# Block 0 attention cut to one key tile, key/value clearing removed, and early memory-weight loads and packing reordered

A Trainium2 kernel in raw Bass, reviewed for correctness before it was run.

## The reference

~~~python
import math
import jax, jax.numpy as jnp
from jax import lax
import numpy as np
D_MODEL = 1024
BATCH = 1
SEQ = 1024
DEPTH = 1
MEM_LEN = 256
EPS = 1e-6
NEG = -1e30
MAX_POS_OFFSET = 4096
MLA_HEADS = 4
MLA_NOPE = 64
MLA_ROPE = 32
MLA_V = 64
MLA_Q_RANK = 192
MLA_KV_RANK = 128
MLA_OUT = MLA_HEADS * MLA_V
ROPE_THETA = 10000.0
LRU_WIDTH = 512
LRU_BLOCKS = 8
LRU_BLOCK = LRU_WIDTH // LRU_BLOCKS
CONV_W = 4
LRU_C = 8.0
DIFF_HEADS = 4
DIFF_DK = 32
DIFF_DV = 2 * DIFF_DK
DIFF_QK = DIFF_HEADS * 2 * DIFF_DK
DIFF_OUT = DIFF_HEADS * DIFF_DV
MIX_WIDTH = MLA_OUT + LRU_WIDTH + DIFF_OUT
IN_SPLITS = (
    MLA_Q_RANK,
    MLA_Q_RANK + MLA_KV_RANK,
    MLA_Q_RANK + MLA_KV_RANK + MLA_ROPE,
    MLA_Q_RANK + MLA_KV_RANK + MLA_ROPE + LRU_WIDTH,
    MLA_Q_RANK + MLA_KV_RANK + MLA_ROPE + 2 * LRU_WIDTH,
    MLA_Q_RANK + MLA_KV_RANK + MLA_ROPE + 2 * LRU_WIDTH + DIFF_QK,
    MLA_Q_RANK + MLA_KV_RANK + MLA_ROPE + 2 * LRU_WIDTH + 2 * DIFF_QK,
)
IN_WIDTH = MLA_Q_RANK + MLA_KV_RANK + MLA_ROPE + 2 * LRU_WIDTH + 2 * DIFF_QK + DIFF_OUT
N_BUCKETS = 32
MAX_DIST = 128
CROSS_HEADS = 4
CROSS_DH = D_MODEL // CROSS_HEADS
PEER_HEADS = 8
PEER_NKEYS = 128
PEER_EXPERTS = PEER_NKEYS * PEER_NKEYS
PEER_TOPK = 16
PEER_DQ = 128
Q_BLOCK = 128
TOKEN_BLOCK = 128
kernel_name = 'hybrid_mla_rglru_diffattn_peer'
def rmsnorm(x, g):
    x32 = x.astype(jnp.float32)
    y = x32 * lax.rsqrt(jnp.mean(x32 * x32, axis=-1, keepdims=True) + EPS)
    return (y * g.astype(jnp.float32)).astype(x.dtype)
def rope(x, pos):
    r = x.shape[-1]
    inv = ROPE_THETA ** (-jnp.arange(0, r, 2, dtype=jnp.float32) / r)
    ang = pos.astype(jnp.float32)[..., None] * inv
    if x.ndim == 4:
        ang = ang[:, :, None, :]
    cos, sin = jnp.cos(ang), jnp.sin(ang)
    x32 = x.astype(jnp.float32)
    x1, x2 = x32[..., : r // 2], x32[..., r // 2:]
    return jnp.concatenate([x1 * cos - x2 * sin, x1 * sin + x2 * cos], axis=-1).astype(x.dtype)
def t5_bucket(rel):
    n = jnp.maximum(-rel, 0)
    max_exact = N_BUCKETS // 2
    large = max_exact + (jnp.log(jnp.maximum(n, 1).astype(jnp.float32) / max_exact)
                         / math.log(MAX_DIST / max_exact) * (N_BUCKETS - max_exact)).astype(jnp.int32)
    large = jnp.minimum(large, N_BUCKETS - 1)
    return jnp.where(n < max_exact, n, large)
def causal_depthwise_conv(x, w, b):
    s = x.shape[1]
    xp = jnp.pad(x, ((0, 0), (CONV_W - 1, 0), (0, 0)))
    y = b
    for k in range(CONV_W):
        y = y + xp[:, k:k + s] * w[k]
    return y
def _linear_combine(c1, c2):
    a1, b1 = c1
    a2, b2 = c2
    return a1 * a2, a2 * b1 + b2
def rg_lru_branch(x_in, gate_in, conv_w, conv_b, w_a, b_a, w_x, b_x, lam):
    b, s, _ = x_in.shape
    xc = causal_depthwise_conv(x_in, conv_w, conv_b)
    xb = xc.reshape(b, s, LRU_BLOCKS, LRU_BLOCK)
    r = jax.nn.sigmoid(jnp.einsum('bsgi,gij->bsgj', xb, w_a) + b_a).reshape(b, s, LRU_WIDTH)
    i = jax.nn.sigmoid(jnp.einsum('bsgi,gij->bsgj', xb, w_x) + b_x).reshape(b, s, LRU_WIDTH)
    log_a = -LRU_C * r.astype(jnp.float32) * jax.nn.softplus(-lam.astype(jnp.float32))
    a = jnp.exp(log_a)
    u = jnp.sqrt(-jnp.expm1(2.0 * log_a)) * (i * xc).astype(jnp.float32)
    _, h = lax.associative_scan(_linear_combine, (a, u), axis=1)
    return h.astype(x_in.dtype) * jax.nn.gelu(gate_in, approximate=False)
def causal_block_attention(q_nope, q_rope, k_nope, k_rope, v_mla, q_d, k_d, v_d, positions, rel_bias, lam):
    b, s = positions.shape
    n_blocks = s // Q_BLOCK
    k_idx = jnp.arange(s)
    mla_scale = 1.0 / math.sqrt(MLA_NOPE + MLA_ROPE)
    diff_scale = 1.0 / math.sqrt(DIFF_DK)
    def one_block(blk):
        start = blk * Q_BLOCK
        sl = lambda t: lax.dynamic_slice_in_dim(t, start, Q_BLOCK, axis=1)
        q_idx = start + jnp.arange(Q_BLOCK)
        mask = k_idx[None, :] <= q_idx[:, None]
        s1 = (jnp.einsum('bqhd,bkhd->bhqk', sl(q_nope), k_nope)
              + jnp.einsum('bqhr,bkr->bhqk', sl(q_rope), k_rope)).astype(jnp.float32) * mla_scale
        p1 = jax.nn.softmax(jnp.where(mask, s1, NEG), axis=-1).astype(v_mla.dtype)
        o_mla = jnp.einsum('bhqk,bkhd->bqhd', p1, v_mla)
        rel = positions[:, None, :] - sl(positions)[:, :, None]
        bias = jnp.moveaxis(rel_bias[t5_bucket(rel)], -1, 1).astype(jnp.float32)
        s2 = jnp.einsum('bqhcd,bkhcd->bhcqk', sl(q_d), k_d).astype(jnp.float32) * diff_scale + bias[:, :, None]
        p2 = jax.nn.softmax(jnp.where(mask, s2, NEG), axis=-1)
        w = (p2[:, :, 0] - lam * p2[:, :, 1]).astype(v_d.dtype)
        o_diff = jnp.einsum('bhqk,bkhd->bqhd', w, v_d)
        return o_mla, o_diff
    o_mla, o_diff = lax.map(one_block, jnp.arange(n_blocks))
    o_mla = jnp.moveaxis(o_mla, 0, 1).reshape(b, s, MLA_HEADS, MLA_V)
    o_diff = jnp.moveaxis(o_diff, 0, 1).reshape(b, s, DIFF_HEADS, DIFF_DV)
    return o_mla, o_diff
def hybrid_mixer(h, positions, rel_bias, layer_idx, w_in, q_norm, w_uq, kv_norm, w_ukv,
                 conv_w, conv_b, w_a, b_a, w_x, b_x, lru_lambda, diff_lambda, diff_norm,
                 out_norm_mla, out_norm_lru, w_out):
    b, s, _ = h.shape
    c_q, c_kv, k_r, x_lru, g_lru, q_d, k_d, v_d = jnp.split(h @ w_in, IN_SPLITS, axis=-1)
    q = (rmsnorm(c_q, q_norm) @ w_uq).reshape(b, s, MLA_HEADS, MLA_NOPE + MLA_ROPE)
    q_nope, q_rope = q[..., :MLA_NOPE], rope(q[..., MLA_NOPE:], positions)
    kv = (rmsnorm(c_kv, kv_norm) @ w_ukv).reshape(b, s, MLA_HEADS, MLA_NOPE + MLA_V)
    k_nope, v_mla = kv[..., :MLA_NOPE], kv[..., MLA_NOPE:]
    k_rope = rope(k_r, positions)
    q_d = q_d.reshape(b, s, DIFF_HEADS, 2, DIFF_DK)
    k_d = k_d.reshape(b, s, DIFF_HEADS, 2, DIFF_DK)
    v_d = v_d.reshape(b, s, DIFF_HEADS, DIFF_DV)
    lam_init = 0.8 - 0.6 * math.exp(-0.3 * layer_idx)
    dl = diff_lambda.astype(jnp.float32)
    lam = jnp.exp(jnp.sum(dl[0] * dl[1])) - jnp.exp(jnp.sum(dl[2] * dl[3])) + lam_init
    o_mla, o_diff = causal_block_attention(q_nope, q_rope, k_nope, k_rope, v_mla,
                                           q_d, k_d, v_d, positions, rel_bias, lam)
    o_diff = (rmsnorm(o_diff, diff_norm) * (1.0 - lam_init)).reshape(b, s, DIFF_OUT)
    o_mla = rmsnorm(o_mla.reshape(b, s, MLA_OUT), out_norm_mla)
    o_lru = rmsnorm(rg_lru_branch(x_lru, g_lru, conv_w, conv_b, w_a, b_a, w_x, b_x, lru_lambda), out_norm_lru)
    y = jnp.concatenate([o_mla, o_lru, o_diff], axis=-1)
    return y @ w_out
def memory_cross_attention(h, mem_n, w_cq, w_ckv, w_co):
    b, s, d = h.shape
    m = mem_n.shape[1]
    q = (h @ w_cq).reshape(b, s, CROSS_HEADS, CROSS_DH)
    k, v = jnp.split(mem_n @ w_ckv, 2, axis=-1)
    k = k.reshape(b, m, CROSS_HEADS, CROSS_DH)
    v = v.reshape(b, m, CROSS_HEADS, CROSS_DH)
    sc = jnp.einsum('bshd,bmhd->bhsm', q, k).astype(jnp.float32) * (1.0 / math.sqrt(CROSS_DH))
    p = jax.nn.softmax(sc, axis=-1).astype(v.dtype)
    o = jnp.einsum('bhsm,bmhd->bshd', p, v).reshape(b, s, d)
    return o @ w_co
def peer_ffn(h, w_q, keys, u, v):
    b, s, d = h.shape
    q = (h @ w_q).reshape(b, s, PEER_HEADS, 2, PEER_DQ // 2)
    sc = jnp.einsum('bshcd,cnd->bshcn', q, keys).astype(jnp.float32)
    top_s, top_i = lax.top_k(sc, PEER_TOPK)
    cand = top_s[..., 0, :, None] + top_s[..., 1, None, :]
    best_s, best_c = lax.top_k(cand.reshape(b, s, PEER_HEADS, PEER_TOPK * PEER_TOPK), PEER_TOPK)
    ia = best_c // PEER_TOPK
    ib = best_c % PEER_TOPK
    experts = (jnp.take_along_axis(top_i[..., 0, :], ia, axis=-1) * PEER_NKEYS
               + jnp.take_along_axis(top_i[..., 1, :], ib, axis=-1))
    g = jax.nn.softmax(best_s, axis=-1).astype(h.dtype)
    n_blk = (b * s) // TOKEN_BLOCK
    hb = h.reshape(n_blk, TOKEN_BLOCK, d)
    eb = experts.reshape(n_blk, TOKEN_BLOCK, PEER_HEADS, PEER_TOPK)
    gb = g.reshape(n_blk, TOKEN_BLOCK, PEER_HEADS, PEER_TOPK)
    def block(args):
        xt, et, gt = args
        act = jax.nn.gelu(jnp.einsum('td,thkd->thk', xt, u[et]), approximate=False)
        return jnp.einsum('thk,thkd->td', gt * act, v[et])
    y = lax.map(block, (hb, eb, gb))
    return y.reshape(b, s, d)
def setup_inputs(seed: int = 0) -> dict:
    key = jax.random.key(seed)
    ks = jax.random.split(key, 40)
    f32 = jnp.float32
    L, D = DEPTH, D_MODEL
    def nrm(i, shape, scale):
        return jax.random.normal(ks[i], shape, f32) * scale
    def gain(i, shape):
        return 1.0 + 0.02 * jax.random.normal(ks[i], shape, f32)
    x = nrm(0, (BATCH, SEQ, D), 1.0)
    mem = nrm(1, (BATCH, MEM_LEN, D), 1.0)
    offset = jax.random.randint(ks[2], (BATCH, 1), 0, MAX_POS_OFFSET, dtype=jnp.int32)
    positions = offset + jnp.arange(SEQ, dtype=jnp.int32)[None, :]
    rel_bias = nrm(3, (N_BUCKETS, DIFF_HEADS), 0.2)
    norm_mix = gain(4, (L, D))
    w_in = nrm(5, (L, D, IN_WIDTH), D ** -0.5)
    mla_q_norm = gain(6, (L, MLA_Q_RANK))
    mla_w_uq = nrm(7, (L, MLA_Q_RANK, MLA_HEADS * (MLA_NOPE + MLA_ROPE)), MLA_Q_RANK ** -0.5)
    mla_kv_norm = gain(8, (L, MLA_KV_RANK))
    mla_w_ukv = nrm(9, (L, MLA_KV_RANK, MLA_HEADS * (MLA_NOPE + MLA_V)), MLA_KV_RANK ** -0.5)
    lru_conv_w = nrm(10, (L, CONV_W, LRU_WIDTH), CONV_W ** -0.5)
    lru_conv_b = nrm(11, (L, LRU_WIDTH), 0.01)
    lru_w_a = nrm(12, (L, LRU_BLOCKS, LRU_BLOCK, LRU_BLOCK), LRU_BLOCK ** -0.5)
    lru_b_a = nrm(13, (L, LRU_BLOCKS, LRU_BLOCK), 0.01)
    lru_w_x = nrm(14, (L, LRU_BLOCKS, LRU_BLOCK, LRU_BLOCK), LRU_BLOCK ** -0.5)
    lru_b_x = nrm(15, (L, LRU_BLOCKS, LRU_BLOCK), 0.01)
    a_pow = jax.random.uniform(ks[16], (L, LRU_WIDTH), f32, 0.9, 0.999)
    a0 = a_pow ** (1.0 / LRU_C)
    lru_lambda = jnp.log(a0) - jnp.log1p(-a0)
    diff_lambda = nrm(17, (L, 4, DIFF_DK), 0.1)
    diff_norm = gain(18, (L, DIFF_DV))
    out_norm_mla = gain(19, (L, MLA_OUT))
    out_norm_lru = gain(20, (L, LRU_WIDTH))
    w_out = nrm(21, (L, MIX_WIDTH, D), MIX_WIDTH ** -0.5)
    norm_cross = gain(22, (L, D))
    norm_mem = gain(23, (L, D))
    w_cq = nrm(24, (L, D, D), D ** -0.5)
    w_ckv = nrm(25, (L, D, 2 * D), D ** -0.5)
    w_co = nrm(26, (L, D, D), D ** -0.5)
    norm_ffn = gain(27, (L, D))
    peer_w_q = nrm(28, (L, D, PEER_HEADS * PEER_DQ), D ** -0.5)
    peer_keys = nrm(29, (L, 2, PEER_NKEYS, PEER_DQ // 2), (PEER_DQ // 2) ** -0.5)
    peer_u = nrm(30, (L, PEER_EXPERTS, D), D ** -0.5)
    peer_v = nrm(31, (L, PEER_EXPERTS, D), PEER_HEADS ** -0.5)
    norm_final = gain(32, (D,))
    return {'x': x, 'mem': mem, 'positions': positions, 'rel_bias': rel_bias,
            'norm_mix': norm_mix, 'w_in': w_in,
            'mla_q_norm': mla_q_norm, 'mla_w_uq': mla_w_uq, 'mla_kv_norm': mla_kv_norm, 'mla_w_ukv': mla_w_ukv,
            'lru_conv_w': lru_conv_w, 'lru_conv_b': lru_conv_b, 'lru_w_a': lru_w_a, 'lru_b_a': lru_b_a,
            'lru_w_x': lru_w_x, 'lru_b_x': lru_b_x, 'lru_lambda': lru_lambda,
            'diff_lambda': diff_lambda, 'diff_norm': diff_norm,
            'out_norm_mla': out_norm_mla, 'out_norm_lru': out_norm_lru, 'w_out': w_out,
            'norm_cross': norm_cross, 'norm_mem': norm_mem, 'w_cq': w_cq, 'w_ckv': w_ckv, 'w_co': w_co,
            'norm_ffn': norm_ffn, 'peer_w_q': peer_w_q, 'peer_keys': peer_keys,
            'peer_u': peer_u, 'peer_v': peer_v, 'norm_final': norm_final}
def reference(x, mem, positions, rel_bias, norm_mix, w_in, mla_q_norm, mla_w_uq, mla_kv_norm, mla_w_ukv,
              lru_conv_w, lru_conv_b, lru_w_a, lru_b_a, lru_w_x, lru_b_x, lru_lambda,
              diff_lambda, diff_norm, out_norm_mla, out_norm_lru, w_out,
              norm_cross, norm_mem, w_cq, w_ckv, w_co,
              norm_ffn, peer_w_q, peer_keys, peer_u, peer_v, norm_final):
    for l in range(DEPTH):
        h = rmsnorm(x, norm_mix[l])
        x = x + hybrid_mixer(h, positions, rel_bias, l, w_in[l], mla_q_norm[l], mla_w_uq[l],
                             mla_kv_norm[l], mla_w_ukv[l], lru_conv_w[l], lru_conv_b[l],
                             lru_w_a[l], lru_b_a[l], lru_w_x[l], lru_b_x[l], lru_lambda[l],
                             diff_lambda[l], diff_norm[l], out_norm_mla[l], out_norm_lru[l], w_out[l])
        h = rmsnorm(x, norm_cross[l])
        x = x + memory_cross_attention(h, rmsnorm(mem, norm_mem[l]), w_cq[l], w_ckv[l], w_co[l])
        h = rmsnorm(x, norm_ffn[l])
        x = x + peer_ffn(h, peer_w_q[l], peer_keys[l], peer_u[l], peer_v[l])
    return rmsnorm(x, norm_final)
_drawn_inputs = setup_inputs
def setup_inputs(seed=0):
    import zlib
    import numpy as np
    out = dict(_drawn_inputs(seed))
    spreads = {}
    factors = {'mla_q_norm': 4.084,
     'mla_kv_norm': 2.921,
     'lru_b_a': 8.0,
     'lru_b_x': 8.0,
     'diff_lambda': 8.0,
     'diff_norm': 4.633,
     'out_norm_mla': 4.093,
     'out_norm_lru': 3.354,
     'norm_cross': 8.0,
     'norm_mem': 7.977,
     'norm_ffn': 24.568,
     'norm_final': 7.491}
    for name, (base, spread) in spreads.items():
        noise = np.random.default_rng([zlib.crc32(name.encode()), seed]).standard_normal(out[name].shape)
        drawn = base * np.exp(spread * noise) if base else spread * noise
        out[name] = __import__('jax').numpy.asarray(drawn.astype(out[name].dtype))
    for name, factor in factors.items():
        out[name] = (out[name] * factor).astype(out[name].dtype)
    return out
~~~

## The kernel before

This version passed the check below.

Parts that the change does not touch are left out, as marked.

~~~python
import math
from contextlib import ExitStack
import concourse.bass as bass
import numpy as np
from concourse import mybir
F32 = mybir.dt.float32
I32 = mybir.dt.int32
U32 = mybir.dt.uint32
ALU = mybir.AluOpType
ACT = mybir.ActivationFunctionType
AX_X = mybir.AxisListType.X
P = 128
D = 1024
KT = D // P
SEQ = 1024
NB = SEQ // P
MEM = 256
MT = MEM // P
EPS = 1e-6
NEG = -1e30
MLA_H, NOPE, ROPE, MLA_V = 4, 64, 32, 64
Q_RANK, KV_RANK = 192, 128
MLA_SCALE = 1.0 / math.sqrt(NOPE + ROPE)
ROPE_THETA = 10000.0
LRU_W, LRU_G, CONV_W = 512, 64, 4
LT = LRU_W // P
DIFF_H, DK, DV = 4, 32, 64
DIFF_SCALE = 1.0 / math.sqrt(DK)
LAM_INIT = 0.8 - 0.6 * math.exp(-0.3 * 0)
CROSS_H = 4
CROSS_SCALE = 1.0 / math.sqrt(D // CROSS_H)
BUCKETS, MAX_DIST = 32, 128
HEADS, NKEYS, TOPK = 8, 128, 16
EXPERTS = HEADS * TOPK
HALF = 512
W_RING = 4
U_RING = 9
V_RING = 9
STEP = 8
STEPS = EXPERTS // STEP
IN_TILES = 17
MEM_SLICES = 4 * KT
BLOCK_SLICES = 2 * (IN_TILES + 4 * KT)
IN_SLICES = 2 * IN_TILES
CURVE = 2 * SEQ
PITCH = CURVE + P
_COLS = [("mix", KT), ("cross", KT), ("mem", KT), ("ffn", KT), ("qn", 2), ("kvn", 1), ("yn", KT), ("conv_w", CONV_W * LT),
         ("conv_b", LT), ("gate_b", 2 * LT), ("lam", LT), ("freq", 1), ("sign", 1)]
COL, N_COLS = {}, 0
# ... lines 50 to 58 left out
TWO_PI_A = 6.28125
TWO_PI_B = float(np.float32(np.round((2 * math.pi - TWO_PI_A) * 2 ** 21) / 2 ** 21))
TWO_PI_C = 2 * math.pi - TWO_PI_A - TWO_PI_B
ROUND = 1.5 * 2.0 ** 23
PIECES = [("norm_mix", 1.5), ("project_0", 3.9), ("project_1", 5.9), ("project_2", 4.2), ("latents", 0.9),
# ... lines 64 to 69 left out
FIRST_STAGES = ["norm_mix"] + [f"project_{g}" for g in range(5)]
NEXT_STAGES = ["next_square", "next_norm"] + [f"next_{g}" for g in range(5)]
FRONT_END = EXPERTS
# ... lines 73 to 84 left out
TENSOR_STOPS = [
# ... lines 86 to 133 left out
VECTOR_STOPS = [
# ... lines 135 to 183 left out
SCALAR_STOPS = [
    {"latents": (1, 7), "mla_up": (10,), "gates": (14, 18, 20), "mla_0": (28, 30), "mla_1": (30, 30), "mla_2": (32, 32),
     "mla_3": (32, 34), "diff_0": (34, 38, 42), "diff_1": (42, 42, 42), "diff_2": (47, 47, 48), "diff_3": (48, 51, 53),
     "norm_cross": (59,), "cross_q": (59, 60, 67), "cross_scores": (71,), "cross_mix": (73, 73, 74), "norm_ffn": (82,),
     "peer_q": (82, 84, 88), "next_square": (90,), "peer_scores": (90,), "next_0": (104, 109), "next_1": (114, 114),
     "next_2": (117, 120), "next_4": (125, 125), "choose_1": (125, 125)},
    {"latents": (1, 7), "mla_up": (10,), "gates": (14, 18, 20), "mla_0": (28, 30), "mla_1": (30, 30), "mla_2": (32, 32),
     "mla_3": (32, 34), "diff_0": (34, 38, 42), "diff_1": (42, 42, 42), "diff_2": (47, 47, 48), "diff_3": (48, 51, 53),
     "norm_cross": (59,), "cross_q": (59, 60, 67), "cross_scores": (71,), "cross_mix": (73, 73, 74), "norm_ffn": (82,),
     "peer_q": (82, 84, 88), "next_square": (90,), "peer_scores": (90,), "next_0": (104, 109), "next_1": (114, 114),
     "next_2": (117, 120), "next_4": (125, 125), "choose_1": (125, 125)},
    {"latents": (1, 7), "mla_up": (10,), "gates": (14, 18, 20), "mla_0": (28, 30), "mla_1": (30, 30), "mla_2": (32, 32),
     "mla_3": (32, 34), "diff_0": (34, 38, 42), "diff_1": (42, 42, 42), "diff_2": (47, 47, 48), "diff_3": (48, 51, 53),
     "norm_cross": (59,), "cross_q": (59, 60, 67), "cross_scores": (71,), "cross_mix": (73, 73, 74), "norm_ffn": (82,),
     "peer_q": (82, 84, 88), "next_square": (90,), "peer_scores": (90,), "next_0": (104, 109), "next_1": (114, 114),
     "next_2": (117, 120), "next_4": (125, 125), "choose_1": (125, 125)},
    {"latents": (1, 7), "mla_up": (10,), "gates": (14, 18, 20), "mla_0": (28, 30), "mla_1": (30, 30), "mla_2": (32, 32),
     "mla_3": (32, 34), "diff_0": (34, 38, 42), "diff_1": (42, 42, 42), "diff_2": (47, 47, 48), "diff_3": (48, 51, 53),
     "norm_cross": (59,), "cross_q": (59, 60, 67), "cross_scores": (71,), "cross_mix": (73, 73, 74), "norm_ffn": (82,),
     "peer_q": (82, 84, 88), "next_square": (90,), "peer_scores": (90,), "next_0": (104, 109), "next_1": (114, 114),
     "next_2": (117, 120), "next_4": (125, 125), "choose_1": (125, 125)},
    {"latents": (1, 7), "mla_up": (10,), "gates": (14, 18, 20), "mla_0": (28, 30), "mla_1": (30, 30), "mla_2": (32, 32),
     "mla_3": (32, 34), "diff_0": (34, 38, 42), "diff_1": (42, 42, 42), "diff_2": (47, 47, 48), "diff_3": (48, 51, 53),
     "norm_cross": (59,), "cross_q": (59, 60, 67), "cross_scores": (71,), "cross_mix": (73, 73, 74), "norm_ffn": (82,),
     "peer_q": (82, 84, 88), "next_square": (90,), "peer_scores": (90,), "next_0": (104, 109), "next_1": (114, 114),
     "next_2": (117, 120), "next_4": (125, 125), "choose_1": (125, 125)},
    {"latents": (1, 7), "mla_up": (10,), "gates": (14, 18, 20), "mla_0": (28, 30), "mla_1": (30, 30), "mla_2": (32, 32),
     "mla_3": (32, 34), "diff_0": (34, 38, 42), "diff_1": (42, 42, 42), "diff_2": (47, 47, 48), "diff_3": (48, 51, 53),
     "norm_cross": (59,), "cross_q": (59, 60, 67), "cross_scores": (71,), "cross_mix": (73, 73, 74), "norm_ffn": (82,),
     "peer_q": (82, 84, 88), "next_square": (90,), "peer_scores": (90,), "next_0": (104, 109), "next_1": (114, 114),
     "next_2": (117, 120), "next_4": (125, 125), "choose_1": (125, 125)},
    {"latents": (1, 7), "mla_up": (10,), "gates": (14, 18, 20), "mla_0": (28, 30), "mla_1": (30, 30), "mla_2": (32, 32),
     "mla_3": (32, 34), "diff_0": (34, 38, 42), "diff_1": (42, 42, 42), "diff_2": (47, 47, 48), "diff_3": (48, 51, 53),
     "norm_cross": (59,), "cross_q": (59, 60, 67), "cross_scores": (71,), "cross_mix": (73, 73, 74), "norm_ffn": (82,),
     "peer_q": (82, 84, 88), "peer_scores": (90,), "choose_1": (125, 125)},
]
CROSS_PACKS = 12
MEM_AT = [24] * 4 + [26] * 4 + [28] * 3 + [29] * 2 + list(range(31, 45)) + [51, 54, 57, 59, 59]
def pieces(p):
    return [i for i, at in enumerate(MEM_AT) if at == p]
LOOPS = [(1, 2, 2), (2, 3, 3), (3, 4, 4), (4, 5, 5), (5, 6, 6), (6, 7, 7), (7, 8, 8)]
GATE_LAG = 1
DIAG_LAG = STEP + 2
SUM_LAG = STEP + 5
GATHER_LAG = STEP + 4
SHARE = 8
TAIL = EXPERTS - 24
SUM_SLOTS = 7
ADD_SLOTS = 1
FIRST = EXPERTS // 2
NEAR = 4
PAIRS = NEAR * TOPK + (TOPK - NEAR) * NEAR
OUT_STEPS = 9
SUM_AT, SQUARE_AT, SCALE_AT, STORE_AT, HAND_AT = SUM_LAG, SUM_LAG + 1, SUM_LAG + 1, SUM_LAG + 3, SUM_LAG + 5
END = EXPERTS + SUM_LAG
def program(nc, x, wstream, columns, w_uq, w_ukv, w_gates, keys_t, ffn_gain, final_gain, mem, positions, pos_cols,
            rel_bias, diff_lambda, peer_u, peer_v, out):
    with ExitStack() as ctx:
        def sb(name, shape, dt=F32):
            return ctx.enter_context(nc.sbuf_tensor(name, shape, dt))
        def pb(name, cols):
            return ctx.enter_context(nc.psum_tensor(name, [P, cols], F32))
        def sem(name):
            return ctx.enter_context(nc.semaphore(name))
        rows = sb("rows", [P, U_RING + V_RING, D])
        u_rows, v_rows = rows[:, 0:U_RING, :], rows[:, U_RING:U_RING + V_RING, :]
        w_ring = sb("w_ring", [P, W_RING, 2 * HALF])
        ident = sb("ident", [P, P])
        ones = sb("ones", [P, P])
# ... lines 253 to 336 left out
        bias_d = nc.dram_tensor("bias_rows", (DIFF_H + 1, (SEQ + P) * PITCH), F32, kind="Internal").ap()
        bias_rows = bias_d.rearrange("h (r c) -> h r c", c=PITCH)
        slanted = bias_d[:, 1:1 + P * (PITCH + 1)].rearrange("h (p c) -> h p c", c=PITCH + 1)
        packed = nc.dram_tensor("packed", (BLOCK_SLICES // 2, P, 2 * HALF), F32, kind="Internal").ap()
        rope_d = nc.dram_tensor("rope_rows", (2, ROPE, SEQ), F32, kind="Internal").ap()
# ... lines 342 to 416 left out
        class Pace:
# ... lines 418 to 423 left out
            def to(self, r):
                if self.bp is not None:
                    for p in range(self.at, r):
                        self.position(self.bp, p)
                elif self.opening is not None:
                    for p in range(self.at, r):
                        self.opening(p)
                self.at = max(self.at, r)
            def part(self, share):
                self.to(int(self.first + share * (self.last - self.first)) if self.bp is None else next(self.ahead))
            def run(self, front, b):
                for name, self.first, self.last in spans():
# ... lines 436 to 445 left out
        def stages(front, last=False):
            return {n: f for n, f in front.items() if n not in FIRST_STAGES and not (last and n in NEXT_STAGES)}
        def row_of(bp, p, lag):
            j = p - lag
            if j >= 0:
                return (bp, j) if j < EXPERTS else (bp, None)
            return (bp, None) if isinstance(bp, int) and bp == 0 else (bp - 1, j + EXPERTS)
        def row_slot(b, j, ring):
            return (b * EXPERTS + j) % ring
        def row_landings(b, j, ring):
            return 16 * ((b * EXPERTS + j) // ring + 1)
        def ends_block(bp, p, at):
            return p == at and not (isinstance(bp, int) and bp == 0)
        wide = [NB]
        def key_tiles(b):
            return 2 if isinstance(b, int) and b == 0 else wide[0]
        def turn_groups(b):
            n = key_tiles(b)
            half = (n + 1) // 2 if n <= 4 else 4
            return [(0, half, ps_p[1][:, :]), (half, n, ps_s[:, HALF:] if n <= 4 else ps_p[1][:, :])]
        def wait_more(eng, semaphore, waited, n):
            eng.wait_ge(semaphore, eng.snap(waited) + n)
            eng.reg_add(waited, waited, n)
        block = ctx.enter_context(nc.Block())
        @block.sync
        def _(sp):
            def load_pair(i, n):
                ge(sp, w_used, n - 2 * W_RING + 2)
                dst = w_ring[:, slot_of(n), :]
                if n < MEM_SLICES + BLOCK_SLICES:
                    dst, src = dst.rearrange("p (s c) -> p s c", s=2), wstream[i:i + 2].rearrange("s p c -> p s c")
                else:
                    src = packed[(i - MEM_SLICES) // 2]
                sp.dma_start(dst, src).then_inc(w_landed[slot_of(n)], 16)
            def pack(first, last):
                for i in range(first, last):
                    src = wstream[MEM_SLICES + 2 * i:MEM_SLICES + 2 * i + 2].rearrange("s p c -> p s c")
                    sp.dma_start(packed[i].rearrange("p (s c) -> p s c", s=2), src)\
                      .then_inc(first_packed if i < IN_TILES else rest_packed, 16)
            sp.dma_start(cols[:, :], columns).then_inc(cols_in, 16)
            sp.dma_start(x_in[:, :], x[0:P, :]).then_inc(x_landed, 16)
            sp.dma_start(table[:, :], rel_bias.partition_broadcast(P)).then_inc(rows_in, 16)
            sp.dma_start(g_cur[:, 0:4 * DK], diff_lambda.partition_broadcast(P)).then_inc(rows_in, 16)
            for i in range(0, 2 * W_RING, 2):
                load_pair(MEM_SLICES + i, i)
            for t in range(MT):
                sp.dma_start(mem_x[t][:, :], mem[t * P:(t + 1) * P, :]).then_inc(mem_in, 16)
# ... lines 493 to 515 left out
            def store_rows():
# ... lines 517 to 531 left out
                sp.nop()
            def front_loads(b, c0, c1):
                for i in range(c0, c1, 2):
                    if b or i >= 2 * W_RING:
# ... lines 536 to 561 left out
            w_at = {"project_0": (0, 3), "project_1": (3, 7), "project_2": (7, 11), "project_3": (11, 15),
                    "project_4": (15, 17), "mix_out": (17, 25), "cross_q": (25, 33), "cross_out": (33, 41),
                    "peer_q": (41, 49)}
            ahead_slices = 2 * W_RING
            front = {n: (lambda b, r=r: front_loads(b, per_tile * r[0], per_tile * r[1])) for n, r in w_at.items()}
            for g in range(5):
                front[f"next_{g}"] = lambda b, g=g: front[f"project_{g}"](b + 1)
            def cross_q(b):
                load_x(b + 1)
                front_loads(b, per_tile * 25, per_tile * 33)
            def project_3(b):
                front_loads(b, per_tile * 11, per_tile * 15)
                if isinstance(b, int) and b == 0:
                    store_rope()
                load_rope(b)
            def project_4(b):
                front_loads(b, per_tile * 15, per_tile * 17)
                if isinstance(b, int) and b == 0:
                    for i in range(0, 2 * W_RING, 2):
                        load_pair(i, IN_SLICES + i)
                    store_curves()
                    store_rows()
                    load_bias(b, DIFF_H)
                    load_bias(b, 0)
                    return
                load_bias(b, DIFF_H)
                front_loads(b, per_tile * 17, per_tile * 17 + ahead_slices)
            def opening(p):
                for i in pieces(p):
                    if i % 2 == 0:
                        continue
                    pack(i - 1, i + 1)
                    i += 2 * W_RING - 1
                    if i < MEM_SLICES:
                        load_pair(i, IN_SLICES + i)
                    else:
                        front_loads(0, IN_SLICES + (i - MEM_SLICES), IN_SLICES + (i - MEM_SLICES) + 2)
            def mix_out(b):
                front_loads(b, per_tile * 17 + ahead_slices, per_tile * 25)
            front["project_3"], front["project_4"], front["mix_out"], front["cross_q"] = project_3, project_4, mix_out, cross_q
            for h in range(1, DIFF_H):
                front[f"diff_{h - 1}"] = lambda b, h=h: load_bias(b, h)
            mask_tiles = [2]
            def first_next(b):
                sp.wait_ge(first_packed, 16 * IN_TILES)
                front_loads(1, 0, per_tile * 3)
            pace = Pace(None, opening)
            pace.run(front | {"cross_scores": lambda b: pack(MEM_SLICES, MEM_SLICES + CROSS_PACKS),
                              "top_0": lambda b: pack(MEM_SLICES + CROSS_PACKS, BLOCK_SLICES // 2), "next_0": first_next}, 0)
            pace = Pace(None)
            front["latents"] = lambda b: load_bias(b, 0)
            sp.wait_ge(rest_packed, 16 * (BLOCK_SLICES // 2 - IN_TILES))
            for first, last, wide[0] in LOOPS:
                mask_tiles[0] = max(n for f, _, n in LOOPS if f <= last)
                if first == NB - 1:
                    front["cross_q"] = lambda b: front_loads(b, per_tile * 25, per_tile * 33)
                with sp.Fori(first, last) as b:
                    pace.run(stages(front, last=first == NB - 1), b)
            sp.wait_ge(fin_stored, 16 * NB)
        @block.gpsimd
        def _(pool):
            pool.memset(ident[:, :], 0.0).then_inc(pool_step, 1)
            pool.iota(away_i.bitcast(I32), [[0, 1]], base=P - 1, channel_multiplier=-1).then_inc(consts_made, 1)
            pool.iota(iota_i[:, :], [[1, TOPK]], base=0, channel_multiplier=0).then_inc(consts_made, 1)
            pool.wait_ge(pool_step, 1)
            pool.affine_select(out=ident[:, :], in_=ident[:, :], compare_op=ALU.not_equal, fill=1.0, base=0,
                               pattern=[[-1, P]], channel_multiplier=1).then_inc(consts_made, 1)
            pool.iota(counted.bitcast(I32), [[1, BUCKETS // 2 + 1]], base=0, channel_multiplier=0).then_inc(consts_made, 1)
            for k, start in enumerate(bucket_starts() + [3.0e38]):
                if k >= BUCKETS // 2:
                    pool.memset(limits[:, k + 1:k + 2], start).then_inc(pre["limits"], 1)
            pool.memset(conv_in[:, :, 0:CONV_W - 1], 0.0).then_inc(cleared, 1)
            pool.memset(h_last[:, :], 0.0).then_inc(cleared, 1)
            pool.wait_ge(pre["flag"], 1)
            for t in (k_mla[:, :, P:], k_diff[:, :, P:], v_mla[:, 1:, :], v_diff[:, 1:, :]):
                pool.memset(t, 0.0).then_inc(cleared, 1)
            pool.memset(curve[DIFF_H][:, 0:SEQ], 0.0).then_inc(pre["blank"], 1)
            for h in range(DIFF_H, -1, -1):
                pool.memset(curve[h][:, SEQ:CURVE], NEG).then_inc(pre["blank"], 1)
            waited = dict.fromkeys((u_used, ids_handed, v_ids_handed), 0)
            def wait_next(semaphore):
                waited[semaphore] += 1
                pool.wait_ge(semaphore, waited[semaphore])
            def gather_u(b, j):
                wait_next(u_used)
                slot = row_slot(b, j, U_RING)
                pool.indirect_dma_start(u_rows[:, slot, :], None, peer_u,
                                        bass.IndirectOffsetOnAxis(ap=ids_u[:, j:j + 1], axis=0)).then_inc(u_landed[slot], 16)
            def gather_v(b, j):
                slot = row_slot(b, j, V_RING)
                before = b * EXPERTS + j - V_RING
                if before >= 0:
                    held, row = before // EXPERTS, before % EXPERTS
                    if on_vector(held, row):
                        pool.wait_ge(v_added, ADD_SLOTS + adds_before(held, row) + 1)
                    else:
                        pool.wait_ge(v_used, SUM_SLOTS + sums_before(held, row) + 1)
                ids = ids_u if j < FIRST else ids_v
                pool.indirect_dma_start(v_rows[:, slot, :], None, peer_v,
                                        bass.IndirectOffsetOnAxis(ap=ids[:, j:j + 1], axis=0)).then_inc(v_landed[slot], 16)
            def retrieve(b, more):
# ... lines 663 to 669 left out
                for k in range(GATHER_LAG):
                    if more and k == 0:
                        wait_next(ids_handed)
                    if more:
# ... lines 674 to 740 left out
        def _(pe):
# ... lines 742 to 760 left out
            def mem_piece(i):
# ... lines 762 to 770 left out
                else:
                    n, kt = divmod(i - 2 * KT, KT)
                    if kt == 0:
                        pe.wait_ge(pre["k_out"], 4 if n else 2)
                    w = mem_slice(i)
                    for t in range(MT):
# ... lines 777 to 871 left out
                    for i in range(LT):
                        ins = pe.matmul(ps_p[a][:, i * P:(i + 1) * P], wgate[:, a, i, :], lru_x[:, i, :], start=True, stop=True)
                    ins.then_inc(gate_ps, 1)
            def recur(b):
                pace.part(0.5)
                pe.wait_ge(lru_sq, b + 1)
                for i in range(LT):
                    ins = pe.matmul(ps_p[0][:, 0:P], ones[:, :], lru_t[:, i, :], start=(i == 0), stop=(i == LT - 1))
                ins.then_inc(lru_sum, 1)
            def turn_p(b, m, src):
                for g, (t0, t1, bank) in enumerate(turn_groups(b)):
                    if g and key_tiles(b) > 4:
                        pe.wait_ge(pT_made, 16 * b + (2 * m + 1))
                    for t in range(t0, t1):
                        ins = pe.transpose(bank[:, (t - t0) * P:(t - t0 + 1) * P], src[:, t * P:(t + 1) * P], ident[:, :])
                    ins.then_inc(p_turned, 1)
            def key_spans(b):
                n = key_tiles(b) * P
                return [(c, min(c + 512, n)) for c in range(0, n, 512)]
            def scores(b, n):
                ge(pe, s_max, 12 * b + n)
                for c0, c1 in key_spans(b):
                    if n < MLA_H:
                        ins = pe.matmul(ps_s[:, c0:c1], q_mla[0:NOPE + ROPE, n, :], k_mla[:, n, c0:c1], start=True, stop=True)
                    else:
                        half = n - MLA_H
                        r = DK * (half % 4)
                        ins = pe.matmul(ps_s[:, c0:c1], q_diff[r:r + DK, half // 4, :], k_diff[r:r + DK, half // 4, c0:c1],
                                        start=True, stop=True)
                ins.then_inc(s_ps, 1)
            def values(b, m, bank, v, h):
                pe.wait_ge(pT_made, 16 * b + (2 * m + 2))
                for t in range(key_tiles(b)):
                    ins = pe.matmul(bank[:, h * DV:(h + 1) * DV], pT[:, t, :], v[:, t, h * DV:(h + 1) * DV],
                                    start=(t == 0), stop=(t == key_tiles(b) - 1))
                ins.then_inc(pv_ps, 1)
            def mla(b, h):
                if h == 0:
                    pe.wait_ge(q_nope, b + 1)
# ... lines 911 to 1011 left out
            for h in range(4):
                front[f"mla_{h}"] = lambda b, h=h: mla(b, h)
                front[f"diff_{h}"] = lambda b, h=h: diff(b, h)
            def add_row(bp, p):
                bp, j = row_of(bp, p, SUM_LAG)
                if j is not None and not on_vector(bp, j):
                    n = sums_before(bp, j)
                    pe.wait_ge(diag_made, n + 1)
# ... lines 1020 to 1024 left out
                        ins = pe.matmul(ps_sum[:, c * 512:(c + 1) * 512], diag[:, n % 4, :], v_rows[:, slot, c * 512:(c + 1) * 512],
                                        start=(j == 0), stop=(n == sums_before(bp + 1, 0) - 1), skip_group_check=True)
                    ins.then_inc(v_used, 1)
            pe.nop().then_inc(v_used, SUM_SLOTS)
            pe.wait_ge(ones_made, 1)
            pe.wait_ge(consts_made, 3)
            def first_project():
                project(0, 0, 0, 3)
                curves()
            def second_project():
                project(0, 1, 3, 4)
                turn_mem()
            def first_up():
                pe.wait_ge(consts_in, 96)
                mla_up(0)
            def first_mla():
                pe.wait_ge(cleared, 6)
                mla(0, 0)
            pace = Pace(add_row, opening, TENSOR_STOPS)
            pace.run(front | {"project_0": lambda b: first_project(), "project_1": lambda b: second_project(),
                              "mla_up": lambda b: first_up(), "mla_0": lambda b: first_mla()}, 0)
            for pace.body, (first, last, wide[0]) in enumerate(LOOPS):
                if first == 2:
                    front["mla_up"] = later_up
                if first == NB - 1:
                    front["peer_scores"] = last_scores
                with pe.Fori(first, last) as b:
                    pace.start(b - 1)
                    pace.run(stages(front, last=first == NB - 1), b)
            pace.start(NB - 1)
            pace.to(SUM_LAG - 1)
            pe.wait_ge(handed, NB)
            spread(gain_line, gain_spread)
            pace.to(END)
        @block.scalar
        def _(act):
            def copy(dst, src, scale=1.0):
                return act.activation(dst, src, ACT.Copy, scale=scale)
            def square_x(b, n):
                if n == 0:
                    act.wait_ge(x_landed, 16 * b + 16)
                else:
                    act.wait_ge(out_added, 4 * b + 2 * n)
                act.activation((xs if n else e1)[:, :], (x_next if n else x_in)[:, :], ACT.Square, accum_out=small[:, n:n + 1]).then_inc(squared, 1)
            def square_mem():
                for t in range(MT):
                    act.wait_ge(mem_in, 16 * MT)
                    if t:
                        act.wait_ge(pre["square"], t)
                    act.activation(pT[:, :, :].rearrange("p a b -> p (a b)"), mem_x[t][:, :], ACT.Square,
                                   accum_out=small[:, 122 + t:123 + t]).then_inc(pre["square"], 1)
            def out_curves():
                act.wait_ge(pre["curve_ps"], 1)
                for h in range(DIFF_H):
                    copy(curve[h][:, 0:near], bc(h_cur[:, h * P:h * P + 1], [P, near]))
                    copy(curve[h][:, near:SEQ], h_cur[:, h * P:(h + 1) * P]).then_inc(pre["curve"], 1)
            def early_exps():
                act.wait_ge(pre["abs"], 1)
# ... lines 1083 to 1085 left out
            def spread_angles():
                act.wait_ge(cols_in, 16)
                at, own = slice(COL["freq"], COL["freq"] + 2), slice(NOPE, NOPE + ROPE)
                for a in (0, 1, 3):
                    copy(cols[a * ROPE:(a + 1) * ROPE, at], cols[own, at]).then_inc(pre["spread"], 1)
            def rope_sines():
                for c, t in enumerate((cosines, sines)):
# ... lines 1093 to 1099 left out
            def opening(p):
                for i in pieces(p - 1):
                    i += 1
                    if i <= 2 * KT and i % 4 == 0:
                        f = i // 4 - 1
                        act.wait_ge(w_used, IN_SLICES + 4 * (f + 1))
                        copy(mem_k[:, 2 * f:2 * f + 2, :].rearrange("p a b -> p (a b)"), mem_banks[f][:, :])\
                            .then_inc(pre["k_out"], 1)
                    elif i in (3 * KT, 4 * KT):
                        n = i // KT - 3
                        act.wait_ge(w_used, IN_SLICES + 2 * KT + KT * (n + 1))
                        for t in range(MT):
                            copy(mem_v[:, t, n * 512:(n + 1) * 512], mem_banks[2 * n + t][:, :]).then_inc(pre["v_out"], 1)
            def project_0(b):
                pace.part(1)
                act.wait_ge(w_used, products(b, 6))
                copy(latent.rearrange("p a t -> p (a t)"), ps_p[0][:, 0:3 * P])
                copy(k_swap[NOPE:NOPE + ROPE, :], ps_p[0][96:128, P:2 * P]).then_inc(proj_out[0], 1)
            def project_1(b):
                pace.part(1)
                act.wait_ge(w_used, products(b, 14))
                copy(q_diff.rearrange("p a t -> p (a t)"), ps_p[1][:, 0:2 * P], DIFF_SCALE)
                copy(k_diff[:, :, bass.ds(b * P, P)], ps_p[1][:, 2 * P:4 * P].rearrange("p (a t) -> p a t", a=2)).then_inc(proj_out[1], 1)
            def project_2(b):
                pace.part(1)
                act.wait_ge(w_used, products(b, 22))
                copy(conv_in[:, :, CONV_W - 1:], ps_p[0][:, :].rearrange("p (a t) -> p a t", a=LT)).then_inc(proj_out[2], 1)
            def project_3(b):
                pace.part(1)
# ... lines 1129 to 1131 left out
            def project_4(b):
                pace.part(1)
                act.wait_ge(w_used, products(b, 34))
                copy(v_diff[:, bass.ds(b, 1), :].rearrange("p a c -> p (a c)"), ps_p[0][:, 0:2 * P]).then_inc(proj_out[4], 1)
            def mla_up(b):
                act.wait_ge(up_q, b + 1)
                copy(e1[NOPE:NOPE + ROPE, 0:512], ps_p[1][96:128, :]).then_inc(q_swap, 1)
                copy(q_mla[0:NOPE, :, :].rearrange("p a t -> p (a t)"), ps_p[1][0:NOPE, :], MLA_SCALE).then_inc(q_nope, 1)
                act.wait_ge(up_k, b + 1)
                copy(k_mla[0:NOPE, :, bass.ds(b * P, P)], ps_p[0][0:NOPE, :].rearrange("p (a t) -> p a t", a=MLA_H)).then_inc(kv_out, 1)
                act.wait_ge(up_v, b + 1)
                copy(v_mla[:, bass.ds(b, 1), :].rearrange("p a c -> p (a c)"), ps_up).then_inc(kv_out, 1)
            def gates(b):
                pace.part(0.1)
# ... lines 1146 to 1155 left out
                for i in range(LT):
                    ins = act.activation(lru_t[:, i, :], lru_t[:, i, :], ACT.Tanh, bias=lru_c[:, LT + i:LT + i + 1],
                                         scale=lru_c[:, LT + i:LT + i + 1])
                ins.then_inc(decay_out, 1)
                pace.part(0.5)
                act.wait_ge(root_in, b + 1)
                act.activation(lru_t.rearrange("p a t -> p (a t)"), lru_t.rearrange("p a t -> p (a t)"), ACT.Sqrt).then_inc(root_out, 1)
            def exp_scores(b, n, buf):
                act.wait_ge(s_max, 12 * b + n + 1)
                keys_n = key_tiles(b) * P
                act.activation(buf[:, 0:keys_n], buf[:, 0:keys_n], ACT.Exp, bias=small[:, 32 + n:33 + n],
                               accum_out=small[:, 48 + n:49 + n]).then_inc(s_exp, 1)
            def out_pT(b, m):
                for g, (t0, t1, bank) in enumerate(turn_groups(b)):
                    act.wait_ge(p_turned, 16 * b + (2 * m + g + 1))
                    copy(pT[:, t0:t1, :].rearrange("p a t -> p (a t)"), bank[:, 0:(t1 - t0) * P]).then_inc(pT_made, 1)
            def mla(b, h):
                for n in ((0, 1), (2,), (3,), ())[h]:
                    exp_scores(b, n, (e0, e1)[n % 2])
                pace.part(0.4)
                out_pT(b, h)
            def diff(b, h):
                exp_scores(b, 4 + 2 * h, e0)
                pace.part(0.2)
                exp_scores(b, 5 + 2 * h, e1)
                pace.part(0.65)
                out_pT(b, 4 + h)
            def queries(b, n):
                for g in range(2):
                    pace.part((g + 1) / 2)
                    act.wait_ge(w_used, products(b, (50, 82)[n] + 8 * (g + 1)))
                    copy(feat_a[:, g * 512:(g + 1) * 512], ps_p[g][:, :], CROSS_SCALE if n == 0 else 1.0).then_inc(q_out, 1)
            def cross_scores(b):
                act.wait_ge(c_max, b + 1)
# ... lines 1190 to 1193 left out
            def cross_mix(b):
                pace.part(0.6)
                for g in range(2):
                    act.wait_ge(c_turned, 2 * b + g + 1)
                    copy(pT[:, 4 * g:4 * g + 4, :].rearrange("p a t -> p (a t)"), ps_p[g][:, :]).then_inc(c_pT, 1)
                pace.part(1)
                for g in range(2):
                    act.wait_ge(co_ps, 2 * b + g + 1)
                    copy(feat_b[:, g * 512:(g + 1) * 512], ps_p[g][:, :]).then_inc(co_out, 1)
            def peer_scores(b):
                act.wait_ge(rooted, b + 1)
                for g in range(2):
                    act.wait_ge(k_ps, 2 * b + g + 1)
                    copy((e0, e1)[g][:, :], ps_s[:, :], small[:, 105:106]).then_inc(k_out, 1)
            def choose(b):
                pace.part(0.5)
# ... lines 1210 to 1273 left out
        def _(dve):
# ... lines 1275 to 1420 left out
            def latents(b):
                dve.wait_ge(proj_out[0], b + 1)
                dve.tensor_tensor(pT[:, 0:3, :], latent, latent, ALU.mult).then_inc(lat_sq, 1)
                pace.part(0.7)
                dve.wait_ge(lat_sum, b + 1)
# ... lines 1426 to 1434 left out
            def mla_up(b):
# ... lines 1436 to 1439 left out
                dve.tensor_tensor(k_mla[rr, :, bass.ds(b * P, P)], bc(pT[rr, 3:4, :], [ROPE, MLA_H, P]),
                                  bc(pT[rr, 4:5, :], [ROPE, MLA_H, P]), ALU.add).then_inc(k_rope, 1)
                cos, sin = (bc(rope_t[rr, c:c + 1, :], [ROPE, MLA_H, P]) for c in range(2))
                straight = e1[rr, 512:1024].rearrange("p (a t) -> p a t", a=MLA_H)
# ... lines 1444 to 1489 left out
            def masked_max(b, n, buf, bias):
# ... lines 1491 to 1494 left out
                dve.tensor_scalar(small[:, 32 + n:33 + n], small[:, 16 + n:17 + n], -1.0, None, ALU.mult).then_inc(s_max, 1)
            def mla(b, h):
                if h == 0:
                    dve.wait_ge(bias_landed[0], 48 * b + 16)
                for n in ((0, 1), (2,), (3,), ())[h]:
                    if n >= 2:
                        dve.wait_ge(p_turned, 16 * b + 2 * (n - 1))
                    masked_max(b, n, (e0, e1)[n % 2], bias_t[:, 0, :])
                if h == MLA_H - 2:
                    dve.nop().then_inc(bias_used, 1)
            def diff(b, h):
                dve.wait_ge(bias_landed[(h + 1) % 2], (32, 48)[h % 2] * b + 16 * ((h + 1) // 2 + 1))
                bias = bias_t[:, (h + 1) % 2, :]
                dve.wait_ge(p_turned, 16 * b + (2 * (4 + h) if h else 2 * 3))
                masked_max(b, 4 + 2 * h, e0, bias)
                pace.part(0.2)
                if h == 0:
                    dve.wait_ge(p_turned, 16 * b + 2 * 4)
                masked_max(b, 5 + 2 * h, e1, bias)
                dve.nop().then_inc(bias_used, 1)
# ... lines 1515 to 1570 left out
            def top16(values, indices, sources, share0, share1):
                n = len(sources)
                for first in (0, 8):
# ... lines 1574 to 1580 left out
                    for v, i, s in zip(values, indices, sources):
                        dve.max_index(i[:, first:first + 8], v[:, first:first + 8], s).then_inc(top_step, 1)
                        if first == 0:
                            dve.match_replace(s, v[:, 0:8], s, -3.0e38).then_inc(top_step, 1)
                    wait_more(dve, top_step, top_waited, 2 * n if first == 0 else n)
            def top(b, g):
                pace.part(0.2)
# ... lines 1588 to 1723 left out
            def first_latents():
# ... lines 1725 to 1730 left out
                decays()
                dve.wait_ge(cleared, 2)
            first_columns()
            pace = Pace(position, None, VECTOR_STOPS)
# ... lines 1735 to 1753 left out
def kernel(x, mem, positions, rel_bias, norm_mix, w_in, mla_q_norm, mla_w_uq, mla_kv_norm, mla_w_ukv, lru_conv_w, lru_conv_b,
# ... lines 1755 to 1758 left out
    A = np.asarray
# ... lines 1760 to 1813 left out
    aps = {k: nc.dram_tensor("in_" + k, v.shape, mybir.dt.from_np(v.dtype), kind="ExternalInput").ap() for k, v in ins.items()}
    out = nc.dram_tensor("out", (SEQ, D), F32, kind="ExternalOutput").ap()
# ... lines 1816 to 1819 left out
~~~

## The change

Block 0 has only one causal key tile, so the change computes one tile there instead of two and drops the clearing of the unused key and value tiles that the second tile required. The transpose-and-copy handshake keeps its count of two per product by raising its semaphores by two when there is a single group. On the load queue, two pairs of memory weights move ahead of the bias-row stores. Later weight loads go ahead of the packing copies, and more of the packing moves from the cross-score stage to the top-16 stage.

~~~diff
--- before.py
+++ after.py
@@ -216,9 +216,10 @@
      "mla_3": (32, 34), "diff_0": (34, 38, 42), "diff_1": (42, 42, 42), "diff_2": (47, 47, 48), "diff_3": (48, 51, 53),
      "norm_cross": (59,), "cross_q": (59, 60, 67), "cross_scores": (71,), "cross_mix": (73, 73, 74), "norm_ffn": (82,),
      "peer_q": (82, 84, 88), "peer_scores": (90,), "choose_1": (125, 125)},
 ]
-CROSS_PACKS = 12
+CROSS_PACKS = 4
+EARLY_SLICES = 4
 MEM_AT = [24] * 4 + [26] * 4 + [28] * 3 + [29] * 2 + list(range(31, 45)) + [51, 54, 57, 59, 59]
 def pieces(p):
     return [i for i, at in enumerate(MEM_AT) if at == p]
 LOOPS = [(1, 2, 2), (2, 3, 3), (3, 4, 4), (4, 5, 5), (5, 6, 6), (6, 7, 7), (7, 8, 8)]
@@ -457,11 +458,13 @@
         def ends_block(bp, p, at):
             return p == at and not (isinstance(bp, int) and bp == 0)
         wide = [NB]
         def key_tiles(b):
-            return 2 if isinstance(b, int) and b == 0 else wide[0]
+            return 1 if isinstance(b, int) and b == 0 else wide[0]
         def turn_groups(b):
             n = key_tiles(b)
+            if n == 1:
+                return [(0, 1, ps_p[1][:, :])]
             half = (n + 1) // 2 if n <= 4 else 4
             return [(0, half, ps_p[1][:, :]), (half, n, ps_s[:, HALF:] if n <= 4 else ps_p[1][:, :])]
         def wait_more(eng, semaphore, waited, n):
             eng.wait_ge(semaphore, eng.snap(waited) + n)
@@ -579,8 +582,10 @@
                 if isinstance(b, int) and b == 0:
                     for i in range(0, 2 * W_RING, 2):
                         load_pair(i, IN_SLICES + i)
                     store_curves()
+                    for i in range(2 * W_RING, 2 * W_RING + EARLY_SLICES, 2):
+                        load_pair(i, IN_SLICES + i)
                     store_rows()
                     load_bias(b, DIFF_H)
                     load_bias(b, 0)
                     return
@@ -589,14 +594,14 @@
             def opening(p):
                 for i in pieces(p):
                     if i % 2 == 0:
                         continue
+                    at = i + 2 * W_RING - 1
+                    if at >= MEM_SLICES:
+                        front_loads(0, IN_SLICES + (at - MEM_SLICES), IN_SLICES + (at - MEM_SLICES) + 2)
+                    elif at >= 2 * W_RING + EARLY_SLICES:
+                        load_pair(at, IN_SLICES + at)
                     pack(i - 1, i + 1)
-                    i += 2 * W_RING - 1
-                    if i < MEM_SLICES:
-                        load_pair(i, IN_SLICES + i)
-                    else:
-                        front_loads(0, IN_SLICES + (i - MEM_SLICES), IN_SLICES + (i - MEM_SLICES) + 2)
             def mix_out(b):
                 front_loads(b, per_tile * 17 + ahead_slices, per_tile * 25)
             front["project_3"], front["project_4"], front["mix_out"], front["cross_q"] = project_3, project_4, mix_out, cross_q
             for h in range(1, DIFF_H):
@@ -632,10 +637,8 @@
                     pool.memset(limits[:, k + 1:k + 2], start).then_inc(pre["limits"], 1)
             pool.memset(conv_in[:, :, 0:CONV_W - 1], 0.0).then_inc(cleared, 1)
             pool.memset(h_last[:, :], 0.0).then_inc(cleared, 1)
             pool.wait_ge(pre["flag"], 1)
-            for t in (k_mla[:, :, P:], k_diff[:, :, P:], v_mla[:, 1:, :], v_diff[:, 1:, :]):
-                pool.memset(t, 0.0).then_inc(cleared, 1)
             pool.memset(curve[DIFF_H][:, 0:SEQ], 0.0).then_inc(pre["blank"], 1)
             for h in range(DIFF_H, -1, -1):
                 pool.memset(curve[h][:, SEQ:CURVE], NEG).then_inc(pre["blank"], 1)
             waited = dict.fromkeys((u_used, ids_handed, v_ids_handed), 0)
@@ -883,9 +886,9 @@
                     if g and key_tiles(b) > 4:
                         pe.wait_ge(pT_made, 16 * b + (2 * m + 1))
                     for t in range(t0, t1):
                         ins = pe.transpose(bank[:, (t - t0) * P:(t - t0 + 1) * P], src[:, t * P:(t + 1) * P], ident[:, :])
-                    ins.then_inc(p_turned, 1)
+                    ins.then_inc(p_turned, 2 // len(turn_groups(b)))
             def key_spans(b):
                 n = key_tiles(b) * P
                 return [(c, min(c + 512, n)) for c in range(0, n, 512)]
             def scores(b, n):
@@ -1036,14 +1039,11 @@
                 turn_mem()
             def first_up():
                 pe.wait_ge(consts_in, 96)
                 mla_up(0)
-            def first_mla():
-                pe.wait_ge(cleared, 6)
-                mla(0, 0)
             pace = Pace(add_row, opening, TENSOR_STOPS)
             pace.run(front | {"project_0": lambda b: first_project(), "project_1": lambda b: second_project(),
-                              "mla_up": lambda b: first_up(), "mla_0": lambda b: first_mla()}, 0)
+                              "mla_up": lambda b: first_up()}, 0)
             for pace.body, (first, last, wide[0]) in enumerate(LOOPS):
                 if first == 2:
                     front["mla_up"] = later_up
                 if first == NB - 1:
@@ -1167,9 +1167,10 @@
                                accum_out=small[:, 48 + n:49 + n]).then_inc(s_exp, 1)
             def out_pT(b, m):
                 for g, (t0, t1, bank) in enumerate(turn_groups(b)):
                     act.wait_ge(p_turned, 16 * b + (2 * m + g + 1))
-                    copy(pT[:, t0:t1, :].rearrange("p a t -> p (a t)"), bank[:, 0:(t1 - t0) * P]).then_inc(pT_made, 1)
+                    copy(pT[:, t0:t1, :].rearrange("p a t -> p (a t)"), bank[:, 0:(t1 - t0) * P])\
+                        .then_inc(pT_made, 2 // len(turn_groups(b)))
             def mla(b, h):
                 for n in ((0, 1), (2,), (3,), ())[h]:
                     exp_scores(b, n, (e0, e1)[n % 2])
                 pace.part(0.4)
~~~

## The check

The check is the build for the chip, then a run in the instruction-level simulator with its race detector on. The run must end, and the outputs must be finite and agree with the reference within bounds. The ways it can end:

A. it passes
B. a data race: two accesses to the same memory (SBUF, PSUM or DRAM) that nothing orders, a PSUM bank conflict among them
C. a semaphore race: a wait that different increments can meet, or an increment or clear that is not ordered with a wait and can change what the wait sees
D. deadlock or hang: instructions wait on each other for ever, whether the build finds the cycle, the simulator stops, or the run times out
E. NaN or inf turns up in an output or on the way
F. wrong values: finite, but they differ from the reference by more than the check allows
G. a read of memory that was never written or still holds another tile's data, or an access out of bounds
H. the build refuses the kernel: no space, an operand or instruction that the hardware rules do not allow, or a check of the builder such as low-precision accumulation
I. the chip stops the program with an error

## The review, before the run

**Unwritten key and value tiles.** The four removed memsets covered `k_mla[:, :, P:]`, `k_diff[:, :, P:]`, `v_mla[:, 1:, :]` and `v_diff[:, 1:, :]`. A matmul that reads key or value columns that were never written fails the check, so every reader matters.
- Block 0 now has `key_tiles` = 1. `key_spans` gives `[(0, 128)]`, `values` runs only t = 0, and `exp_scores` covers `buf[:, 0:128]`.
- `LOOPS` pairs block 1 with 2 tiles, block 2 with 3, up to block 7 with 8, so a block reads exactly b+1 tiles.
- Tile b is written by that block's own `project_1`, `project_4` and `mla_up`, or by the `next_*` form of the projections. No read reaches an unwritten tile.

**`cleared`.** Two increments remain, from `conv_in` and `h_last`. The visible wait is `dve.wait_ge(cleared, 2)`, which now needs both. The wait for 6 went together with its memsets. Dropping it also removes a PE-after-Pool edge, but PE still waits on `consts_made` for `ident`, and on `q_nope` and the other block-0 handshakes before scoring. The curve memsets come after `cleared` on Pool, so the old wait never ordered them.

**`p_turned` and `pT_made`.** For one group, `2 // len(turn_groups(b))` is 2; for two groups it is 1. Each block still adds 8 × 2 = 16.
- ScalarE waits for 2m+1 and the value jumps from 2m to 2m+2.
- `values` waits for 2m+2, which the single copy supplies.
- The vector waits (`2 * (n - 1)`, `2 * (4 + h)`, `2 * 3`, `2 * 4`) are even and are met by the right transpose.
- Each semaphore has one producing engine, so no foreign increment can meet a wait.

An increment of 2 on a matmul or an activation is new here. The kernel already uses `then_inc(v_used, SUM_SLOTS)` with 7, though on a nop, so a builder refusal is possible but unlikely.

**PSUM.** The single group uses `ps_p[1]`, as group 0 did before. `turn_p` no longer touches the `ps_s[:, HALF:]` half in block 0. `values` waits for the copy out of `ps_p[1]`, as it did before. A one-matmul group has start and stop both true.

**Weight ring.** Memory pairs 0, 2, 4, 6 go out at n = 34..40. The new early loop is `range(8, 12, 2)`, so n = 42 and 44, waiting for `w_used` 36 and 38. In `opening`, i = 1 and 3 give `at` = 8 and 10, which are skipped. i = 5 gives 12, the next pair. i = 25..31 give 32..38, which become block slices 34..41, and `mix_out` continues at 42. No pair is lost or loaded twice, and the reuse guard `n - 2 * W_RING + 2` is unchanged.

**Load-queue order, the least trusted place.** SP now waits for `w_used` ≥ 38 before `store_rows` and both `load_bias` calls. DVE's `mla(0, 0)` needs that bias, and PE's first transposes need DVE. A cycle exists if PE takes memory pieces 0..3 only after `mla_0`.
- `MEM_AT` puts exactly those four at position 24, and 34 + 4 = 38.
- The visible `PIECES` widths reach 16.4 at the end of `latents`. The remaining projections and `mla_up` bring that near 24, in front of the gates.
- Those four slices sit in the four pairs already loaded.
- The rope load is issued in `project_3`, earlier on SP.

So PE reaches 38 without the bias. The exact spans are not shown, so some risk remains.

**Packing.** `opening` packs 0..31, `cross_scores` 32..35 and `top_0` 36..48, which is 49 in all. `first_packed` still gets 17 × 16 and `rest_packed` 32 × 16. Issuing a pack after a load moves no semaphore threshold.

**Bias loads.** `mask_tiles` starts at 2, enough for block 0. Before the change the tile count was b+2 in block 0 and b+1 in the loops, and both were right, so the source offset cannot depend on the tile count.

**Numerics.** The dropped tile was wholly masked and contributed zero after the exponential.

Chances: A 81%, B 5%, C 2%, D 5%, E 1%, F 2%, G 1%, H 3%, I 0%.

Forecast: A.

## The result

The version passed the check. It also gave the right result on a Trainium2 chip.

## An earlier try

An earlier version of this change read memory that it had not written, or went out of bounds:

~~~text
RuntimeError: Attempt to read data for sbuf tensor bias_t (id: 28) accessed memory that's partially uninitialized
~~~

From that version to this one:

~~~diff
--- before.py
+++ after.py
@@ -600,19 +600,19 @@
                         front_loads(0, IN_SLICES + (at - MEM_SLICES), IN_SLICES + (at - MEM_SLICES) + 2)
                     elif at >= 2 * W_RING + EARLY_SLICES:
                         load_pair(at, IN_SLICES + at)
                     pack(i - 1, i + 1)
             def mix_out(b):
                 front_loads(b, per_tile * 17 + ahead_slices, per_tile * 25)
             front["project_3"], front["project_4"], front["mix_out"], front["cross_q"] = project_3, project_4, mix_out, cross_q
             for h in range(1, DIFF_H):
                 front[f"diff_{h - 1}"] = lambda b, h=h: load_bias(b, h)
-            mask_tiles = [1]
+            mask_tiles = [2]
             def first_next(b):
                 sp.wait_ge(first_packed, 16 * IN_TILES)
                 front_loads(1, 0, per_tile * 3)
             pace = Pace(None, opening)
             pace.run(front | {"cross_scores": lambda b: pack(MEM_SLICES, MEM_SLICES + CROSS_PACKS),
                               "top_0": lambda b: pack(MEM_SLICES + CROSS_PACKS, BLOCK_SLICES // 2), "next_0": first_next}, 0)
             pace = Pace(None)
             front["latents"] = lambda b: load_bias(b, 0)
             sp.wait_ge(rest_packed, 16 * (BLOCK_SLICES // 2 - IN_TILES))
~~~

## Which parts matter

Each of these was run through the same check:

- the change without its part at lines 636 to 637 (from `for t in (k_mla[:, :, P:], k_diff[:, :, P:], v_mla[:, 1:, :], v_diff[:`) of the kernel before: passed the check
- the change without its part at lines 887 to 887 (from `ins.then_inc(p_turned, 1)`) of the kernel before: deadlocked ("DeadlockException: Deadlock detected! / simulate(): machine quiescent with 42 timeline(s) still parked — deadlock: /   core 0 I-11013: parked on DeviceAcquire { device: Engine { engine: PE, component: WAIT_STAGE }, role: OTHER, parts: DeviceParts { mask: 65535, mode: 0 } }")
- the change without its part at lines 1040 to 1171 (from `def first_mla():`) of the kernel before: deadlocked ("DeadlockException: Deadlock detected! / simulate(): machine quiescent with 17 timeline(s) still parked — deadlock: /   core 0 I-10980: parked on SemWait { wait: SyncWait { sync_type: semaphore, id: 123, ant_name: Some("cleared"), wait_mode: sem_ge_imm, wait_value: Some(6), wait_reg: None }, receive_overhead_ns: 12 }")

## Why

**Width of the prefetched mask (`mask_tiles`).** This is where the earlier try failed. The block-0 run on the load queue includes the `next_*` stages, and `front[f"next_{g}"] = lambda b, g=g: front[f"project_{g}"](b + 1)` makes its `next_4` call `project_4(1)`. That call issues `load_bias(b, DIFF_H)` for block 1 while `mask_tiles` still has its starting value.

Block 1 has two key tiles, from `(1, 2, 2)` in `LOOPS`. With `mask_tiles = [1]` the run stopped on `bias_t` "partially uninitialized"; the only change from there to the accepted version is `[2]`. Block 0 itself now has one tile, so the setting must follow the block being loaded for, not the block issuing the load. The loops follow the same rule: `max(n for f, _, n in LOOPS if f <= last)` gives 3 for the loop holding only b = 1, whose `next_4` loads for block 2. The body of `load_bias` is left out and the error names no reader, so this chain is inferred from the call structure.

**Transpose count.** In code order, `turn_p` on PE raises `p_turned`, then `out_pT` on ScalarE waits for `16 * b + (2 * m + g + 1)`, copies and raises `pT_made`. `values` on PE then waits for `16 * b + (2 * m + 2)`. One group raising by `2 // len(turn_groups(b))` = 2 keeps each block at 16.

With `ins.then_inc(p_turned, 1)` left in place, two block-0 transposes give 2 while `out_pT` for m = 1 waits for 3. `values` for m = 1, later on PE, needs the copy behind that wait. That run deadlocked. Its message shows a PE instruction parked on PE's own wait stage and names no semaphore, so the count is the explanation rather than the tool text.

**`cleared`.** Two Pool increments remain, from `conv_in` and `h_last`. The removed `first_mla` waited for 6 at the start of PE's `mla_0`. With that part left in, PE parked on `cleared` with wait value 6. Nothing in Pool's stream as printed raises it past 2, so this is an unmet wait rather than a cycle. The same part also held the `pT_made` increment. That half was not run alone, though an increment of 1 would leave `values` for m = 0 at 1 against a wait for 2.

**Key and value tiles without clearing.** Block b reads b + 1 tiles and each is written by its own block's projections. The simulator found no stray read. The accepted version passes without the four memsets and the run that kept them also passed, so the check does not depend on them once one tile is computed.

**Weight ring.** `range(8, 12, 2)` issues n = 42 and 44, waiting for `w_used` 36 and 38. `opening` skips `at` = 8 and 10 and resumes at 12. Without the guard `at >= 2 * W_RING + EARLY_SLICES`, those pairs would be loaded twice (not run). The stores behind these loads reach the queue only if PE uses memory slices 0 to 3 without needing the bias. The pass shows it does. A larger `EARLY_SLICES` was not run.

**Packing.** The pieces cover 0–31, 32–35 and 36–48, 49 in all, which matches `16 * IN_TILES` plus `16 * (BLOCK_SLICES // 2 - IN_TILES)`. Both waits ask for the complete total, so completion order among the copies does not matter for loads issued behind the wait that covers them. Block 0's `next_4` also calls `front_loads` for block 1's slices 34 to 41, which belong to `packed[17]` to `packed[20]`, before SP's wait on `rest_packed`; the body of `front_loads` is left out, so what orders those reads is not shown.

## On a chip

The version also gave the right result on a Trainium2 chip, so the pass is confirmed there for the data run. The Trainium skill's page "PSUM — Partial Sum Buffer" says that colliding accesses to one bank and quadrant raise an error and mostly corrupt data without any stall, so other timings still rest on the same `p_turned` and `pT_made` waits. Nothing shown gives the speed.

## The review in hindsight

The forecast was right. The deciding steps were the recount of `p_turned` and `pT_made` for a single group and the count of tiles read against tiles written. Two part-removal runs deadlocked: one with `p_turned` still raised by one, the other parked on `cleared` with a wait for 6. The review had counted both semaphores.

One reason was incomplete. The review says "`mask_tiles` starts at 2, enough for block 0". Block 0 now computes one tile; the 2 is needed because block 0's `next_4` calls `project_4(1)`, which loads block 1's mask. By the review's reading `[1]` would also have looked sufficient, and that is the version that read uninitialised `bias_t`. The lambda for `next_{g}` and the `f <= last` maximum in the loop code pointed to it before any run, even with `load_bias` left out.

The place the review trusted least, the load queue's wait for `w_used` 38 ahead of the bias stores, was worked out with numbers, and the conclusion held.

## What to carry to other kernels

When a block's tile count is cut, list every transfer issued during that block for the next one, and size it by the block that reads it. When two signalling groups become one, scale the increment or restate the waits, and in either case recheck every wait on that semaphore. When a producer's increments are removed, find every wait whose threshold counted them.
